# A change to a kernel

A Trainium2 kernel in raw Bass. Each change is traced through the code before it is run; then its result is given, and at the end why.

## The inputs

From the reference program:

~~~python
D_MODEL = 1024
BATCH = 1
SEQ = 1024
DEPTH = 1
CONV_WIDTH = D_MODEL
CONV_K = 3
N_Q_HEADS = 16
N_KV_HEADS = 4
HEAD_DIM = 64
ATTN_WIDTH = N_Q_HEADS * HEAD_DIM
KV_WIDTH = N_KV_HEADS * HEAD_DIM
WINDOW = 128
BLOCK = 128
N_BRANCHES = 2
EPS = 1e-6
NEG_INF = -1e30
IN_SIZES = (CONV_WIDTH, CONV_WIDTH, CONV_WIDTH, CONV_WIDTH,
            ATTN_WIDTH, KV_WIDTH, KV_WIDTH, ATTN_WIDTH,
            N_BRANCHES * D_MODEL)
IN_COLS = sum(IN_SIZES)
SPLIT_POINTS = tuple(int(c) for c in np.cumsum(IN_SIZES)[:-1])
N_MEM = 256
MIX_WIDTH = D_MODEL
POOL_WIDTH = MIX_WIDTH // 2
POOL_GROUPS = 4
POOL_GROUP_DIM = POOL_WIDTH // POOL_GROUPS
POOL_WINDOWS = (2, 4, 8, 16)
GLA_VALUE_WIDTH = MIX_WIDTH - POOL_WIDTH
GLA_KEY_WIDTH = GLA_VALUE_WIDTH // 2
GLA_HEADS = 4
GLA_DK = GLA_KEY_WIDTH // GLA_HEADS
GLA_DV = GLA_VALUE_WIDTH // GLA_HEADS
GLA_GATE_RANK = 16
GLA_GATE_NORMALIZER = 16.0
GLA_CHUNK = 64
OFF_Q = POOL_WIDTH
OFF_K = OFF_Q + GLA_KEY_WIDTH
XATTN_HEADS = 4
def setup_inputs(seed=0):
    out = dict(first_inputs(seed))
    for name, value in second_inputs(seed + 1).items():
        if name != "x":
            out[name + "_2"] = value
    return out
def setup_inputs(seed=0):
    import zlib
    import numpy as np
    out = dict(_drawn_inputs(seed))
    spreads = {}
    factors = {'q_norm_g': 8.0,
     'k_norm_g': 8.0,
     'sinks': 25.643,
     'gate_b': 8.0,
     'gk_b_2': 3.309,
     'gla_norm_w_2': 3.01,
     'norm_xattn_w_2': 8.0,
     'norm_mem_w_2': 7.201,
     'ffn_conv_b_2': 46.766,
     'norm_ffn_w_2': 8.0}
    for name, (base, spread) in spreads.items():
        noise = np.random.default_rng([zlib.crc32(name.encode()), seed]).standard_normal(out[name].shape)
        drawn = base * np.exp(spread * noise) if base else spread * noise
        out[name] = __import__('jax').numpy.asarray(drawn.astype(out[name].dtype))
    for name, factor in factors.items():
        out[name] = (out[name] * factor).astype(out[name].dtype)
    return out
~~~

## The kernel

This version passes the check below. Parts that the changes do not touch are left out, as marked.

~~~python
from contextlib import ExitStack
import concourse.bass as bass
from concourse import mybir
F32 = mybir.dt.float32
F32R = mybir.dt.float32r
U32 = mybir.dt.uint32
ALU = mybir.AluOpType
ACT = mybir.ActivationFunctionType
AX_X = mybir.AxisListType.X
P = 128
D = 1024
S = 1024
KT = D // P
HALF = 512
NB = S // P
# ... lines 16 to 25 left out
FF_GROUPS = (8, 8, 6)
# ... lines 27 to 52 left out
T_FF = T_XO + 8
PLAIN = 3
T_DN = T_FF + 2 * PLAIN
T_LAST = T_DN + 16
# ... lines 57 to 70 left out
class Tally:
# ... lines 72 to 76 left out
    def add(self, ins):
        self.n += 1
        ins.then_inc(self.sem, 1)
# ... lines 80 to 89 left out
def hybrid_then_mixer_kernel(nc, x, norm_g, w_in, conv_w, q_norm_g, k_norm_g, sinks, w_conv_out, w_attn_out,
# ... lines 91 to 95 left out
    with ctx:
# ... lines 97 to 103 left out
        A, B, C, DD, E = (base0 + n * BIG for n in range(5))
        WRING = base0 + 5 * BIG
        def at(name, shape, dtype, offset):
            size = 4
            for n in shape[1:]:
                size *= n
            assert offset + size <= end0, (name, offset + size - end0)
            return nc.alloc_sbuf_tensor_at(name, shape, dtype, offset=offset)
# ... lines 112 to 123 left out
        R = keep("R", [P, S], F32)
# ... lines 125 to 229 left out
        mraw = at("mem_raw", [P, 2, D], F32, C + 16384)
# ... lines 231 to 242 left out
        HK = KT // 2
        G0, G1 = T_FF % 2, 1 - T_FF % 2
        slot_at = {"a11": WRING + (2 + G0) * wbytes, "s3": WRING + (4 + G0) * wbytes,
                   "s2": WRING + (2 + G1) * wbytes, "a12": WRING + (4 + G1) * wbytes,
                   "s1": E + 16384, "a22": E + 20480, "s4": E + 24576}
        ahi = {n: at(f"{n}_hi", [P, HK, P], F32R, a) for n, a in slot_at.items()}
# ... lines 249 to 254 stand in the diff
        traw = {n: at(f"{n}_raw", [P, HK, HALF], F32, a + 8192) for n, a in t_at.items()}
        traw["t4"] = at("t4_raw", [P, HK, HALF], F32, E + 20480)
        bx = [at(f"form_term{n}", [P, HALF], F32, a) for n, a in enumerate((TMP + 12352, late - 1536))]
        u2 = at("ffn_u", [P, 2, S + 2], F32, TMP)
        ug, uv = u2[:, 0, :], u2[:, 1, :]
# ... lines 260 to 266 left out
        y = at("y", [P, NB, D], F32, B)
        gfin = at("gfin", [P, D], F32, C)
        ojunk = at("out_squares", [P, NB, P], F32, C + 4 * D)
        HB = NB // 2
        osq = at("out_square_sums", [P, NB, KT], F32, C + 8 * D)
        osum, oroot, oinv = (at(name, [P, NB], F32, C + 8 * D + 1024 + 32 * n)
# ... lines 273 to 275 left out
        bank = [ctx.enter_context(nc.psum_tensor(f"bank{n}", [P, 2, HALF], F32)) for n in range(4)]
        def ps(n):
            return bank[n // 2][:, n % 2, :]
# ... lines 279 to 285 left out
        s_wlo = sem("weights_lo")
        s_acc = sem("acc_ready")
        s_free = sem("acc_free")
# ... lines 289 to 348 left out
        s_ft = sem("out_transposed")
        s_fc = sem("out_copied")
        s_store = sem("out_stored")
# ... lines 352 to 405 left out
        s_alo = sem("weight_forms_lo")
# ... lines 407 to 416 left out
        s_out_squared = sem("out_squared")
        s_out_normed = [sem(f"out_normed{n}") for n in range(2)]
# ... lines 419 to 438 left out
        def x4_form(name, k):
            k0, h = {"b11": (0, 0), "b21": (HK, 0), "b22": (HK, 1), "t4": (0, 1)}[name]
# ... lines 441 to 459 left out
        def _(sp):
            def load(t, slot, src):
                if not isinstance(t, int) or t >= 2:
                    sp.wait_ge(s_wlo, t - 1)
                k = src.shape[1]
                sp.dma_start(wraw[slot][:, 0:k, :], src).then_inc(s_w[slot], 16)
# ... lines 466 to 472 left out
            def load_x(n):
                b, c = slice(n // 2 * 4, n // 2 * 4 + 4), slice(n % 2 * HALF, (n % 2 + 1) * HALF)
                sp.dma_start(xraw[:, b, c], x_v[:, b, c]).then_inc(s_x[n], 16)
# ... lines 476 to 481 left out
            for f in range(KT):
                sp.wait_ge(s_xc, f + 5)
                sp.dma_start(spill_v[:, f, :], xt32[:, f, :]).then_inc(s_spill, 16)
# ... lines 485 to 507 left out
            for j in range(len(X_TILES) + KT):
                t = T_XQ + j
                if j < len(X_TILES):
                    kind, n = X_TILES[j]
                    if kind == "o":
                        h, half = VO[n]
                        wo_h = xattn_wo_2[0][h * XD:(h + 1) * XD, half * HALF:(half + 1) * HALF]
                        if t >= 2:
                            sp.wait_ge(s_wlo, t - 1)
# ... lines 517 to 520 left out
                else:
                    f = j - len(X_TILES)
                    for m in range(2):
                        sp.wait_ge(s_vo_stored[m], 64 if f < 4 else 128)
# ... lines 525 to 528 left out
            def load_gate(p):
                sp.dma_start(wraw[G0][:, :, :], gate_of(p + PLAIN)).then_inc(s_w[G0], 16)
            def load_value(p):
                sp.dma_start(wraw[G1][:, :, :], gate_of(p + (PLAIN + FF_TILES))).then_inc(s_w[G1], 16)
            def store_f(n):
                sp.wait_ge(s_ffn_prod, n + 1)
                sp.dma_start(f_spill[:, cut(n, 1), :].rearrange("p a n -> p (a n)"), yv[:, :]).then_inc(s_fst, 16)
            def load_f(n):
                if n >= 4:
                    sp.wait_ge(s_ffn_hi, n - 3)
                sp.dma_start(fraw[n][:, :], f_spill[:, n, :]).then_inc(s_x[n % 4], 16)
            def next_pair(p, stored=None, last=False):
                sp.wait_ge(s_as, 4 * p + 4)
                sp.wait_ge(s_alo, 7 * p + 3)
                if last:
                    load(T_DN, T_DN % 2, wd[:, :, 0, :])
# ... lines 545 to 548 left out
                sp.wait_ge(s_alo, 7 * p + 6)
                if last:
                    load(T_DN + 1, (T_DN + 1) % 2, wd[:, :, 1, :])
# ... lines 552 to 560 left out
            sp.wait_ge(s_wlo, T_DN - 1)
            load_gate(0)
            sp.wait_ge(s_wlo, T_DN)
# ... lines 564 to 567 left out
            with sp.Fori(2, LASTP) as i:
# ... lines 569 to 571 left out
            for r, done in enumerate((3, 3, 4, 7)):
                sp.wait_ge(s_m, 7 * LASTP + done)
                for n in (2 * r, 2 * r + 1):
                    if n == 0:
                        sp.wait_ge(s_fst, 16 * 8)
# ... lines 577 to 579 left out
            load(T_DN + 2, T_DN % 2, wd[:, :, 2, :])
            store_f(FF_TILES - 1)
            load(T_DN + 3, (T_DN + 1) % 2, wd[:, :, 3, :])
            loads(T_DN + 4, 4, (wd, 4, 2), (wd, 5, 2))
            wd = tiles(ffn_w_down_2[0, 8 * P:16 * P, :])
            loads(T_DN + 8, 8, (wd, 0, 2), (wd, 1, 2))
            wd = tiles(ffn_w_down_2[0, 16 * P:FF_TILES * P, :])
            for r in range(2):
# ... lines 588 to 596 stand in the diff
            built.link(pool.memset(ident[:, :], 0.0))
            built.link(pool.affine_select(out=ident[:, :], in_=ident[:, :], compare_op=ALU.not_equal, fill=1.0,
                                          base=0, pattern=[[-1, P]], channel_multiplier=1))
            built.link(pool.memset(eps[:, :], EPS))
            built.link(pool.memset(ones[:, :], 1.0))
            built.link(pool.memset(head_ones[:, :], 0.0))
# ... lines 603 to 624 left out
            for dst, src in late:
                pool.dma_start(dst, src).then_inc(s_par2, 16)
            def sum_squares(n, f, buf):
# ... lines 628 to 632 left out
                else:
                    pool.wait_ge(s_sum, f + 8 * n)
                    pool.tensor_tensor(ssum[:, :], ssum[:, :], sq[buf][:, :], ALU.add).then_inc(s_sum, 1)
# ... lines 636 to 648 left out
            pool.wait_ge(s_acc, 2 * T_YA)
            for h in range(2):
                for n in range(4):
                    at_ = (slice(0, P), slice(2 * n, 2 * n + 2), slice(h * HALF, (h + 1) * HALF))
                    pool.dma_start(yc32[at_], conv_spill[at_]).then_inc(s_conv_back[4 * h + n], 16)
            pool.wait_ge(s_acc, 2 * T_WO)
# ... lines 655 to 662 left out
            pool.wait_ge(s_acc, 2 * T_P)
# ... lines 664 to 667 left out
            pool.wait_ge(s_acc, 2 * T_XQ)
# ... lines 669 to 681 left out
            pool.wait_ge(s_acc, 2 * T_LAST)
# ... lines 683 to 685 left out
        def _(pe):
            def each(sem, base):
                return lambda k, h: None if h else (sem, base + k + 1)
            def dense(t, slot, hi, lo, k_tiles=KT, ready=None, banks=None):
                pe.wait_ge(s_wlo, t + 1)
                for h in range(2):
# ... lines 692 to 703 left out
                    last.then_inc(s_acc, 1)
# ... lines 705 to 739 left out
            def key_step(t, n):
                h, k = n // KT, n % KT
                pe.wait_ge(s_wlo, t + 1)
# ... lines 743 to 747 left out
                if k == KT - 1:
                    last.then_inc(s_acc, 1)
# ... lines 750 to 890 left out
            pe.wait_ge(s_wlo, T_GL + 1)
            for h in range(2):
# ... lines 893 to 898 left out
                last.then_inc(s_acc, 1)
# ... lines 900 to 983 left out
            def part(t, h, acc, hi, lo, sem, value):
                slot = t % 2
                pe.wait_ge(s_wlo, t + 1)
# ... lines 987 to 992 left out
                last.then_inc(s_acc, 1)
# ... lines 994 to 1031 left out
            def mem_tile(t, slot):
                pe.wait_ge(s_wlo, t + 1)
# ... lines 1034 to 1039 left out
                last.then_inc(s_acc, 2)
            def mem_v_out(t, slot, n):
                h = VO[n][0]
                pe.wait_ge(s_wlo, t + 1)
                pe.wait_ge(s_free, 2 * (T_XQ + X_TILES.index(("v", 2 * h + 1)) + 1))
                for a in range(2):
# ... lines 1046 to 1052 left out
                    last.then_inc(s_acc, 1)
# ... lines 1054 to 1104 left out
            def first_out(h):
                t, slot = T_XO, T_XO % 2
                pe.wait_ge(s_wlo, t + 1)
# ... lines 1108 to 1115 left out
                last.then_inc(s_acc, 1)
# ... lines 1117 to 1136 left out
            def form_product(a, b, to, p, q, inc=1):
                onto = (a, b) not in (("a11", "b11"), ("s1", "t1"))
                first = isinstance(p, int) and p == 0
                pe.wait_ge(s_alo, 7 * p + (WEIGHT_ORDER.index(a) + 1))
# ... lines 1141 to 1143 left out
                for k in range(HK):
# ... lines 1145 to 1149 left out
                    last = pe.matmul(o, alo[a][:, k, :], xh, start=False, stop=(k == HK - 1), skip_group_check=True)
                last.then_inc(s_m, inc)
            def form_step(p, q, first=False, last=False):
                if not last:
                    form_product("s1", "t1", "z", p, q)
                pe.wait_ge(s_cp, 3 * p + 1)
                form_product("s2", "t2", "y", p, q)
                form_product(*(("s1", "t1", "z") if last else ("a12", "b21", "x")), p, q)
                pe.wait_ge(s_cp, 3 * p + 2)
                form_product("s3", "t3", "y", p, q)
                if last:
                    form_product("a12", "b21", "x", p, q)
                else:
                    if not first:
                        pe.wait_ge(s_c, 4 * p - 2)
                    form_product("a11", "b11", "x", p + 1, 1 - q)
# ... lines 1166 to 1169 left out
            form_product("a11", "b11", "x", 0, 0)
            form_step(0, 0, first=True)
# ... lines 1172 to 1176 left out
            def down_tile(t, slot, n0):
                pe.wait_ge(s_wlo, t + 1)
                for h in range(2):
# ... lines 1180 to 1186 left out
                    last.then_inc(s_acc, 1)
            def first_down_tile():
                slot = T_DN % 2
                pe.wait_ge(s_wlo, T_DN + 1)
                for ks in (range(0, 6), range(6, 8)):
                    for h in range(2):
# ... lines 1193 to 1198 left out
                        if ks[-1] == 7:
                            last.then_inc(s_acc, 1)
            first_down_tile()
            down_tile(T_DN + 1, (T_DN + 1) % 2, 0)
            with pe.Fori(1, 4) as i:
                for j in range(2):
                    down_tile(2 * i + (T_DN + j), (T_DN + j) % 2, 0)
            with pe.Fori(4, 8) as i:
                for j in range(2):
# ... lines 1208 to 1224 stand in the diff
                    xh, xl = fhi[m][:, h * HALF:(h + 1) * HALF], flo[m][:, h * HALF:(h + 1) * HALF]
                    pe.matmul(ps(2 * slot + h), whi[slot][:, k, :], xh, start=(k == 0), stop=False)
# ... lines 1227 to 1248 stand in the diff
        @block.scalar
        def _(act):
            def split(t, slot):
                act.wait_ge(s_w[slot], 16 * (t // 2 + 1) + (16 * FORM_PAIRS if t >= T_DN else 0))
                if t >= 2:
                    act.wait_ge(s_acc, 2 * (t - 1))
                n, m = 4 if T_W2P <= t < T_XQ else KT, 16 if t == T_GL else P
                act.activation(whi[slot][:, 0:n, 0:m], wraw[slot][:, 0:n, 0:m], ACT.Copy).then_inc(s_whi, 1)
            def split_at(i, m, t0):
                slot = t0 % 2
                act.wait_ge(s_w[slot], i * (8 * m) + 16 * (t0 // 2 + 1))
                act.wait_ge(s_acc, i * (2 * m) + 2 * (t0 - 1))
                act.activation(whi[slot][:, :, :], wraw[slot][:, :, :], ACT.Copy).then_inc(s_whi, 1)
            def root(n):
                for h in range(2):
                    act.wait_ge(s_ms, 2 * n + h + 1)
                    act.activation(ps(4 + h), ps(4 + h), ACT.Sqrt, bias=eps[:, 0:1], scale=1.0 / D)\
                        .then_inc(s_rs, 1)
            n_par = [0]
            def par(dst, src):
                act.dma_start(dst, src).then_inc(s_par if n_par[0] else s_par1, 16)
# ... lines 1270 to 1273 left out
            for name, n in PARAM_ROWS:
                src = named[name]
                src = src.rearrange("a b (t n) -> (a b t) n", n=P) if name == "conv_w" \
                    else src.rearrange("a (t n) -> (a t) n", n=P)
                par(rows[PCOL[name]:PCOL[name] + n, 0, :], src)
# ... lines 1279 to 1291 left out
            for n in range(2 * KT):
                h, f = n // KT, n % KT
                half = slice(h * HALF, (h + 1) * HALF)
# ... lines 1295 to 1305 left out
                if n == KT + 3 or n == 2 * KT - 1:
                    b = n - KT - 3
                    act.wait_ge(s_sq, b + 4)
                    act.activation(xroot[:, b:b + 4], xss[:, b:b + 4], ACT.Sqrt, bias=eps[:, 0:1],
                                   scale=1.0 / D).then_inc(s_rs, 1)
            act.wait_ge(s_acc, 3)
# ... lines 1312 to 1320 left out
            def q_square(n, h):
                t = Q_TILES[n]
                act.wait_ge(s_acc, 2 * t + h + 1)
# ... lines 1324 to 1344 left out
            def query_root(i):
                act.wait_ge(s_qvar, i + 1)
                part = rq[:, :, i, :, :].rearrange("p b h s -> p b (h s)")
                act.activation(part, part, ACT.Sqrt, bias=eps[:, 0:1], scale=1.0 / DH).then_inc(s_qrs, 1)
# ... lines 1349 to 1599 left out
            def x_q_hi(j, h):
                t, n = T_XQ + j, X_TILES[j][1]
                act.wait_ge(s_acc, 2 * t + h + 1)
                act.activation(xqhi[:, n, h * HALF:(h + 1) * HALF], ps(2 * (t % 2) + h), ACT.Copy).then_inc(s_xq_hi, 1)
            def x_tile(j):
# ... lines 1605 to 1610 left out
                if kind == "k":
                    act.wait_ge(s_acc, 2 * t + 2)
                    act.activation(mkhi[:, n, :], ps(2 * slot)[:, 0:MEM], ACT.Copy).then_inc(s_mem_k_hi_ready, 1)
                    split(t + 2, slot)
                if kind == "v":
                    act.wait_ge(s_acc, 2 * t + 2)
                    act.activation(mvhi[:, n, :], ps(2 * slot)[:, 0:MEM], ACT.Copy).then_inc(s_mem_v_hi_ready, 1)
                    split(t + 2, slot)
                if kind == "o":
# ... lines 1620 to 1624 left out
                    for a in range(2):
                        act.wait_ge(s_acc, 2 * t + a + 1)
# ... lines 1627 to 1638 left out
            act.activation(xroot3[:, :], ps(4)[:, 0:NB], ACT.Sqrt, bias=eps[:, 0:1], scale=1.0 / D).then_inc(s_rs, 2)
# ... lines 1640 to 1664 left out
            def x_turned_hi(u):
                h, j = u // 4, u % 4
                act.wait_ge(s_x_turned, u + 1)
                if u == 4 * XHEADS - 4:
                    act.wait_ge(s_acc, 2 * T_XO)
# ... lines 1670 to 1693 left out
            def square_result(n):
                h, f = n // KT, n % KT
                act.wait_ge(s_ft, n + 1)
                if n >= 2:
                    act.wait_ge(s_out_squared, n - 1)
                for j in range(HB):
                    last = act.activation(ojunk[:, HB * (n % 2) + j, :], ps(4 + n % 4)[:, j * P:(j + 1) * P],
                                          ACT.Square, accum_out=osq[:, HB * h + j, f:f + 1])
                last.then_inc(s_out_squared, 1)
            def result_root(h):
                blocks = slice(HB * h, HB * h + HB)
                act.wait_ge(s_out_summed, h + 1)
                act.activation(oroot[:, blocks], osum[:, blocks], ACT.Sqrt, bias=eps[:, 0:1], scale=1.0 / D)\
                    .then_inc(s_krs, 1)
            def result_norm(b):
                act.wait_ge(s_out_inverse, b // HB + 1)
                act.activation(y[:, b, :], y[:, b, :], ACT.Copy, scale=oinv[:, b:b + 1]).then_inc(s_out_normed[1], 1)
            root(3)
            def weight_hi(name, p, free=None):
                n = WEIGHT_ORDER.index(name)
                first = isinstance(p, int) and p == 0
                src = {"a11": wraw[G0][:, 0:HK, :], "a12": wraw[G0][:, HK:KT, :], "a22": wraw[G1][:, HK:KT, :]}.get(name)
                if src is None:
# ... lines 1717 to 1722 stand in the diff
                if first:
                    if name == "a11":
                        act.wait_ge(s_acc, 2 * (T_DN - 1))
                    if name == "a12":
                        act.wait_ge(s_acc, 2 * T_DN)
                    if name in ("a22", "s4"):
                        act.wait_ge(s_xlo, 40)
                elif name == "a11":
                    act.wait_ge(s_m, 1 if isinstance(p, int) and p == 1 else 7 * p - 8)
                elif name in ("a12", "a22", "s4"):
                    act.wait_ge(s_m, 7 * p + {"a12": -3, "a22": 0, "s4": 1}[name])
                act.activation(ahi[name][:, :, :], src, ACT.Copy).then_inc(s_ahi, 1)
# ... lines 1735 to 1742 left out
            def form_hi(name, k, n):
                act.wait_ge(s_braw, 4 * k + n)
                to = form_of(name, k)[0]
                act.activation(to, traw[name][:, k, :], ACT.Copy).then_inc(s_xhi, 1)
# ... lines 1747 to 1763 left out
            act.wait_ge(s_acc, 2 * T_FF)
            for n in range(PLAIN):
# ... lines 1766 to 1768 left out
                else:
                    weight_hi("a11", 0)
                act.wait_ge(s_free, 2 * t + 2)
                tap0(n, ug, yg, 0)
                if n + 1 == PLAIN:
                    weight_hi("s1", 0)
# ... lines 1775 to 1841 left out
            act.wait_ge(s_acc, 2 * T_DN)
# ... lines 1843 to 1845 left out
            act.wait_ge(s_free, 2 * T_DN)
# ... lines 1847 to 1869 left out
            act.wait_ge(s_acc, 2 * (T_DN + 8))
# ... lines 1871 to 1894 left out
        def _(dve):
            order = Tally(dve, s_dve)
            def split(t, slot):
                dve.wait_ge(s_whi, t + 1)
                n = 4 if isinstance(t, int) and T_W2P <= t < T_XQ else KT
                if isinstance(t, int) and t == T_GL:
                    dve.tensor_tensor(whi[slot][:, :, 16:32], wraw[slot][:, :, 0:16],
                                      whi[slot][:, :, 0:16].bitcast(F32), ALU.subtract).then_inc(s_wlo, 1)
                    return
                dve.tensor_tensor(wlo[slot][:, 0:n, :], wraw[slot][:, 0:n, :], whi[slot][:, 0:n, :].bitcast(F32),
                                  ALU.subtract).then_inc(s_wlo, 1)
            def evac(t, h, slot, dst, parts=(0, P), bank_at=None):
                dve.wait_ge(s_acc, 2 * t + (h + 1))
                lo, hi = parts
                acc = ps(2 * slot + h if bank_at is None else bank_at)
                ins = dve.tensor_tensor(dst, acc[lo:hi, :], R[lo:hi, h * HALF:(h + 1) * HALF], ALU.mult)
# ... lines 1911 to 1945 left out
            def keys(t, h):
                dve.wait_ge(s_acc, 2 * h + t + 1)
# ... lines 1948 to 1970 left out
            def q_evac(n, h):
                t, i, q, j = Q_TILES[n], n // 4, 64 * (n % 4 // 2), n % 2
                dve.wait_ge(s_qsq, 2 * n + h + 1)
                for s in range(2):
                    ins = evac(t, h, t % 2, q32[q:q + 64, i, 2 * j + s, h * HALF:(h + 1) * HALF], (64 * s, 64 * s + 64))
                ins.then_inc(s_free, 1)
# ... lines 1977 to 1990 left out
            def q_square_lo(n):
                dve.wait_ge(s_qsq_hi, n + 1)
                dve.tensor_tensor(qsq_lo[n % 2][:, :], qsq[n % 2][:, :], qsq_hi[n % 2][:, :].bitcast(F32),
                                  ALU.subtract).then_inc(s_qsq_lo, 1)
# ... lines 1995 to 2002 left out
            def query_inverse(i):
                dve.wait_ge(s_qrs, i + 1)
                part = rq[:, :, i, :, :].rearrange("p b h s -> p b (h s)")
                order.link(dve.reciprocal(part, part))
                order.link(dve.tensor_scalar(part, part, float(DH) ** -0.5, None, ALU.mult))
            def value_lo(c):
                dve.wait_ge(s_v, c + 1)
                blocks = vst[:, 1 + 2 * c:3 + 2 * c, :, :]
                dve.tensor_tensor(blocks[:, :, :, DH:P], ps(V_BANKS[c]).rearrange("p (b g n) -> p b g n", b=2, g=KV),
                                  blocks[:, :, :, 0:DH].bitcast(F32), ALU.subtract).then_inc(s_vlo, 1)
# ... lines 2013 to 2036 left out
            def unit_lo(b, g):
# ... lines 2038 to 2040 left out
                dve.tensor_tensor(qlo[g % 2][q:q + 64, :].rearrange("p (h n) -> p h n", h=4), q32[q:q + 64, g // 2, :, cur],
                                  qhd[g % 2][q:q + 64, :].bitcast(F32).rearrange("p (h n) -> p h n", h=4),
                                  ALU.subtract).then_inc(s_plo, 1)
# ... lines 2044 to 2149 left out
            for i in range(2):
                for jj in range(4):
# ... lines 2152 to 2165 left out
                    dve.tensor_tensor(olo[:, fs, :].rearrange("p a n -> p (a n)"), zo[:, :],
                                      ohi[:, fs, :].rearrange("p a n -> p (a n)").bitcast(F32),
                                      ALU.subtract).then_inc(s_zlo, 1)
            def branch(t0, n0, last):
                def merge(i, h):
                    dve.wait_ge(s_gt, i * 2 + (n0 + h + 1))
                    dve.wait_ge(s_acc, i * 4 + (2 * t0 + 2 + h + 1))
# ... lines 2173 to 2177 left out
                    if last:
                        dve.scalar_tensor_tensor(out=m, in0=h1[:, :], scalar=0.5, in1=m, op0=ALU.mult,
                                                 op1=ALU.add).then_inc(s_mg, 1)
# ... lines 2181 to 2186 left out
                def conv_lo(h):
                    half = slice(h * HALF, (h + 1) * HALF)
                    for f in range(KT):
                        dve.wait_ge(s_chi, KT * h + f + 1)
                        dve.tensor_tensor(olo[:, f, half], yc32[:, f, half], ohi[:, f, half].bitcast(F32),
                                          ALU.subtract).then_inc(s_clo, 1)
# ... lines 2193 to 2226 left out
            def residual(n, t0, hi, lo, g):
                with dve.Fori(0, 4) as i:
                    for j in range(2):
# ... lines 2230 to 2233 left out
                        for h in range(2):
                            dve.wait_ge(s_acc, 2 * t + (h + 1))
                            r = resid[:, bass.ds(f, 1), h * HALF:(h + 1) * HALF].rearrange("p a n -> p (a n)")
                            dve.tensor_tensor(r, ps(2 * slot + h), r, ALU.add).then_inc(s_free, 1)
# ... lines 2238 to 2243 left out
            for g, w in enumerate(POOL_WINDOWS):
# ... lines 2245 to 2249 left out
                src, step, bufs = pool32[:, g, :], 1, (pa, pb)
                while step < w:
# ... lines 2252 to 2254 left out
                    src, step, bufs = dst, 2 * step, bufs[::-1]
# ... lines 2256 to 2276 left out
            def log_gates(m):
                b = PCOL["gk_b_2"] + m
                for h in range(2):
# ... lines 2280 to 2283 left out
                    dve.scalar_tensor_tensor(out=ghalf[:, :], in0=gsum[:, half], scalar=2.0, in1=gk[:, m, half],
                                             op0=ALU.mult, op1=ALU.subtract).then_inc(s_gl_min, 1)
# ... lines 2286 to 2381 left out
            def gla_lo(b):
                dve.wait_ge(s_gla_hi, b + 1)
                blk = slice(b * P, (b + 1) * P)
                dve.tensor_tensor(glalo[:, :, blk], go[b % 3][:, :, :], glahi[:, :, blk].bitcast(F32),
                                  ALU.subtract).then_inc(s_gla_lo, 1)
            def pooled_lo(g):
                dve.wait_ge(s_concat_hi, g + 1)
                dve.tensor_tensor(plo[:, g, :], pool32[:, g, :], phi[:, g, :].bitcast(F32),
                                  ALU.subtract).then_inc(s_concat_lo, 1)
            def add_result(t, f, h, acc):
                dve.wait_ge(s_acc, 2 * t + (h + 1))
                r = resid[:, f, h * HALF:(h + 1) * HALF]
                dve.tensor_tensor(r, acc, r, ALU.add).then_inc(s_free, 1)
# ... lines 2395 to 2433 left out
            def x_tile(j):
# ... lines 2435 to 2444 left out
                if kind == "k":
                    dve.wait_ge(s_mem_k_hi_ready, n + 1)
                    dve.tensor_tensor(mklo[:, n, :], ps(2 * slot)[:, 0:MEM], mkhi[:, n, :].bitcast(F32),
                                      ALU.subtract).then_inc(s_free, 2)
                if kind == "v":
                    dve.wait_ge(s_mem_v_hi_ready, n + 1)
                    dve.tensor_tensor(mvlo[:, n, :], ps(2 * slot)[:, 0:MEM], mvhi[:, n, :].bitcast(F32),
                                      ALU.subtract).then_inc(s_free, 2)
# ... lines 2453 to 2466 left out
            for c in range(4):
                dve.wait_ge(s_mem_hi_ready, c + 1)
                for f in range(2 * c, 2 * c + 2):
                    g = PCOL["norm_mem_w_2"] + f
                    last = dve.scalar_tensor_tensor(out=mtlo[:, f, :], in0=ps(4 + c)[:, (f % 2) * MEM:(f % 2 + 1) * MEM],
                                                    scalar=pcol[:, g:g + 1], in1=mthi[:, f, :].bitcast(F32),
                                                    op0=ALU.mult, op1=ALU.subtract)
# ... lines 2474 to 2493 left out
            def x_turned_lo(u):
                h, j = u // 4, u % 4
                dve.wait_ge(s_x_pt_hi, u + 1)
                toks = slice(j * MEM, (j + 1) * MEM)
                dve.tensor_tensor(xplo[:, 2 * h:2 * h + 2, toks], ps(6 + j % 2).rearrange("p (a n) -> p a n", a=2),
                                  xphi[:, 2 * h:2 * h + 2, toks].bitcast(F32), ALU.subtract).then_inc(s_x_pt_lo, 1)
# ... lines 2500 to 2517 left out
            def weight_sum(name, p):
                g, v = wraw[G0], wraw[G1]
                a11, a12, a21, a22 = g[:, 0:HK, :], g[:, HK:KT, :], v[:, 0:HK, :], v[:, HK:KT, :]
                to = araw[name][:, :, :]
                first = isinstance(p, int) and p == 0
                if name == "s1":
# ... lines 2524 to 2529 stand in the diff
                    if first:
                        dve.wait_ge(s_acc, 2 * T_DN)
# ... lines 2532 to 2538 stand in the diff
                    else:
                        dve.wait_ge(s_braw, 16)
                    dve.wait_ge(s_as, 4 * p + 2)
                    ins = dve.tensor_tensor(to, a12, araw["s2"][:, :, :], ALU.subtract)
                if name == "s3":
                    if first:
                        dve.wait_ge(s_acc, 2 * (T_DN - 1))
                        dve.wait_ge(s_w[G0], W_PAIR[G0])
                    else:
                        dve.wait_ge(s_m, 7 * p - 2)
                    ins = dve.tensor_tensor(to, a11, a21, ALU.subtract)
                ins.then_inc(s_as, 1)
            def weight_lo(name, p):
# ... lines 2552 to 2563 stand in the diff
                g = PCOL["norm_ffn_w_2"] + f
                dve.scalar_tensor_tensor(out=to, in0=resid[:, f, h * HALF:(h + 1) * HALF], scalar=pcol[:, g:g + 1],
                                         in1=b, op0=ALU.mult, op1=ALU.subtract).then_inc(s_braw, 1)
            def form_lo(name, k, n):
                dve.wait_ge(s_xhi, 24 + n)
                hi, lo = form_of(name, k)
                dve.tensor_tensor(lo, traw[name][:, k, :], hi.bitcast(F32), ALU.subtract).then_inc(s_xlo, 1)
            chunks = [0]
            def t_forms(k):
# ... lines 2573 to 2577 left out
                form_sum(traw["t2"][:, k, :], HK + k, 1, traw["t1"][:, k, :])
                dve.wait_ge(s_braw, m + 2)
                form_sum(traw["t4"][:, k, :], HK + k, 0, traw["t2"][:, k, :])
                dve.wait_ge(s_bu, 2 * chunks[0])
                form_sum(traw["t3"][:, k, :], HK + k, 1, bx[1][:, :])
# ... lines 2583 to 2586 left out
            def taps(n, u, dst, c, m):
                dve.wait_ge(s_tap0, 2 * n + m)
                col = [pcol[:, cut(n + (c + FFW + 2 * FF_TILES * j), 1)] for j in range(3)]
                order.link(dve.scalar_tensor_tensor(out=dst[:, :], in0=u[:, 1:1 + S], scalar=col[1], in1=dst[:, :],
                                                    op0=ALU.mult, op1=ALU.add))
                dve.scalar_tensor_tensor(out=dst[:, :], in0=u[:, 2:2 + S], scalar=col[2], in1=dst[:, :],
                                         op0=ALU.mult, op1=ALU.add).then_inc(s_tap, 1)
# ... lines 2594 to 2597 left out
            for n in range(PLAIN):
                t = T_FF + 2 * n
                if n:
                    dve.wait_ge(s_tap, 2 * n - 1)
                for h in range(2):
                    evac(t, h, G0, ug[:, 2 + h * HALF:2 + (h + 1) * HALF]).then_inc(s_free, 1)
                if n + 1 < PLAIN:
                    split(t + 2, G0)
                taps(n, ug, yg, 0, 1)
# ... lines 2607 to 2620 stand in the diff
                        evac(t + 1, h, G1, uv[:, 2 + h * HALF:2 + (h + 1) * HALF]).then_inc(s_free, 1)
                else:
                    if n:
                        dve.wait_ge(s_tap, 2 * n)
                    for h in range(2):
                        evac(t + 1, h, G1, uv[:, 2 + h * HALF:2 + (h + 1) * HALF]).then_inc(s_free, 1)
# ... lines 2627 to 2632 left out
            def c12(p, q):
                dve.wait_ge(s_m, 7 * p + 8)
                hi = slice(2 + HALF, 2 + S)
                dve.tensor_tensor(ug[:, hi], ps(FORM_BANKS[q]["z"]), vb[:, :], ALU.add).then_inc(s_c, 1)
# ... lines 2637 to 2641 left out
            def c22(p, q):
                dve.wait_ge(s_cp, 3 * p + 3)
                u = uv[:, 2 + HALF:2 + S]
                dve.tensor_tensor(u, ps(FORM_BANKS[q]["z"]), u, ALU.add).then_inc(s_c, 1)
# ... lines 2646 to 2651 left out
            def f_lo(n):
                dve.wait_ge(s_ffn_hi, n + 1)
                dve.tensor_tensor(flo[n][:, :], fraw[n][:, :], fhi[n][:, :].bitcast(F32), ALU.subtract)\
                    .then_inc(s_ffn_lo, 1)
            def form_step(p, q, first=False, last=False):
                n = p + (PLAIN - 1)
                if not first:
                    c12(p - 1, 1 - q)
                    normed_hi(p - 1)
                weight_lo("s4", p)
                if not last:
                    weight_lo("a11", p + 1)
                if first:
# ... lines 2665 to 2667 left out
                if not first:
                    taps(n, uv, yv, FF_TILES, 1)
                if not last:
                    weight_sum("s1", p + 1)
                if not first:
                    taps(n, ug, yg, 0, 2)
                if not last:
                    weight_sum("s2", p + 1)
                    weight_lo("s1", p + 1)
                    weight_sum("s4", p + 1)
                    weight_lo("a12", p + 1)
                if not first:
                    c22(p, q)
                if last:
                    split(T_DN, T_DN % 2)
                    f_lo(0)
                    f_lo(1)
                if not last:
                    weight_sum("s3", p + 1)
                    weight_lo("s2", p + 1)
                if not first:
                    product(n)
                if not last:
                    weight_lo("s3", p + 1)
# ... lines 2692 to 2697 left out
                if not last:
                    weight_lo("a22", p + 1)
                else:
                    split(T_DN + 1, (T_DN + 1) % 2)
            for k in range(HK):
                form_lo("t4", k, 12 + k + 1)
            weight_lo("s3", 0)
            weight_lo("a22", 0)
            form_step(0, 0, first=True)
# ... lines 2707 to 2720 left out
            for n in range(16):
                t = T_DN + n
                for h in range(2):
                    dve.wait_ge(s_acc, 2 * t + h + 1)
                    r = resid[:, n % KT, h * HALF:(h + 1) * HALF]
                    dve.tensor_tensor(r, ps(2 * (t % 2) + h), r, ALU.add).then_inc(s_free, 1)
                split(t + 2, t % 2)
                if 8 + n < FF_TILES:
# ... lines 2729 to 2741 stand in the diff
                dve.wait_ge(s_krs, h + 5)
# ... lines 2743 to 2750 stand in the diff
                h, f = n // KT, n % KT
# ... lines 2752 to 2758 stand in the diff
                    scale_result(n - 1)
                if n == KT:
                    result_sum(0)
                if n == KT + 1:
                    result_inverse(0)
                    result_norm(0)
                if n == KT + 2:
                    result_norm(2)
# ... lines 2767 to 2773 stand in the diff
        'mem_2', 'norm_mix_w_2', 'w_in_2', 'pool_w_2', 'pool_scale_2', 'gk_w2_2', 'gk_b_2', 'gla_norm_w_2', 'w_out_2',
        'norm_xattn_w_2', 'norm_mem_w_2', 'xattn_wq_2', 'xattn_wkv_2', 'xattn_wo_2', 'norm_ffn_w_2', 'ffn_w_up_2',
        'ffn_conv_w_2', 'ffn_conv_b_2', 'ffn_w_down_2', 'norm_final_w_2']
_OUTS = [((1, 1024, 1024), 'float32')]
def kernel(**inputs):
# ... lines 2779 to 2794 left out
~~~

## The check

Each version is built for the chip and then run in the instruction-level simulator with its race detector on. The run must end, and the outputs must be finite and agree with the reference within bounds. A version can fail by a data race, a semaphore race, a deadlock, NaN or inf, wrong values, a read of memory that it has not written, or a refusal by the build. The simulator fills memory that was never written with NaN and refuses most reads of bytes that still belong to an earlier tile.

## Change 1, to the kernel above

~~~diff
--- before.py
+++ after.py
@@ -249,6 +249,7 @@
         alo = {n: at(f"{n}_lo", [P, HK, P], F32R, a + 2048) for n, a in slot_at.items()}
         araw = {n: at(f"{n}_raw", [P, HK, P], F32, slot_at[n] + 2048) for n in ("s1", "s2", "s3")}
         araw["s4"] = at("s4_raw", [P, HK, P], F32, TMP + 12352)
+        s1_first = at("s1_first_raw", [P, HK, P], F32, slot_at["s3"])
         t_at = {"t1": A, "t2": A + 16384, "t3": E}
         thi = {n: at(f"{n}_hi", [P, HK, HALF], F32R, a) for n, a in t_at.items()}
         tlo = {n: at(f"{n}_lo", [P, HK, HALF], F32R, a + 8192) for n, a in t_at.items()}
@@ -588,9 +589,15 @@
                 loads(T_LAST + 8 * r, 8, (wd, 0, 2), (wd, 1, 2))
             out_v = out[0].rearrange("(b p) d -> p b d", p=P)
             for b in range(NB):
-                sp.wait_ge(s_out_normed[b % 2], b // 2 + 1)
-                sp.dma_start(out_v[:, b, :], y[:, b, :]).then_inc(s_store, 16)
-            sp.wait_ge(s_store, 16 * NB)
+                if b == HB:
+                    for n in range(2):
+                        part = slice(n * HALF, (n + 1) * HALF)
+                        sp.wait_ge(s_out_normed[0], 3 + n)
+                        sp.dma_start(out_v[:, b, part], y[:, b, part]).then_inc(s_store, 16)
+                else:
+                    sp.wait_ge(s_out_normed[b % 2], 5 if b == 6 else b // 2 + 1)
+                    sp.dma_start(out_v[:, b, :], y[:, b, :]).then_inc(s_store, 16)
+            sp.wait_ge(s_store, 16 * (NB + 1))
         @block.gpsimd
         def _(pool):
             built = Tally(pool, s_const)
@@ -1208,17 +1215,19 @@
                     down_tile(2 * i + (T_DN + j), (T_DN + j) % 2, 8)
             def turn_result(n):
                 h, f = n // KT, n % KT
-                pe.wait_ge(s_free, 2 * (T_LAST + n) + 2)
+                pe.wait_ge(s_free, 2 * (T_LAST + n) + (1 if n == 2 * KT - 1 else 2))
                 if n >= 4:
                     pe.wait_ge(s_fc, n - 3)
                 for j in range(HB):
                     b = HB * h + j
+                    if n == 2 * KT - 1 and j == 2:
+                        pe.wait_ge(s_free, 2 * (T_LAST + n) + 2)
                     last = pe.transpose(ps(4 + n % 4)[:, j * P:(j + 1) * P], resid[:, f, b * P:(b + 1) * P],
                                         ident[:, :])
                 last.then_inc(s_ft, 1)
-            def last_steps(n, k0, k1):
+            def last_steps(n):
                 t, h, slot = T_LAST + n, n // KT, (T_LAST + n) % 2
-                for k in range(k0, k1):
+                for k in range(FF_GROUPS[-1]):
                     m = FF_TILES - FF_GROUPS[-1] + k
                     if n % KT == 0:
                         pe.wait_ge(s_ffn_lo, m + 1)
@@ -1227,22 +1236,11 @@
                     pe.matmul(ps(2 * slot + h), whi[slot][:, k, :], xl, start=False, stop=False)
                     last = pe.matmul(ps(2 * slot + h), wlo[slot][:, k, :], xh, start=False,
                                      stop=(k == FF_GROUPS[-1] - 1))
-                if k1 == FF_GROUPS[-1]:
-                    last.then_inc(s_acc, 2)
+                last.then_inc(s_acc, 2)
             for n in range(2 * KT):
-                if n != 1:
-                    pe.wait_ge(s_wlo, T_LAST + n + 1)
-                    pe.wait_ge(s_free, 2 * (T_LAST + n) - 2)
-                if n == 0:
-                    last_steps(0, 0, FF_GROUPS[-1] - 1)
-                    pe.wait_ge(s_wlo, T_LAST + 2)
-                    pe.wait_ge(s_free, 2 * T_LAST)
-                    last_steps(1, 0, FF_GROUPS[-1] - 1)
-                    last_steps(0, FF_GROUPS[-1] - 1, FF_GROUPS[-1])
-                elif n == 1:
-                    last_steps(1, FF_GROUPS[-1] - 1, FF_GROUPS[-1])
-                else:
-                    last_steps(n, 0, FF_GROUPS[-1])
+                pe.wait_ge(s_wlo, T_LAST + n + 1)
+                pe.wait_ge(s_free, 2 * (T_LAST + n) - 2)
+                last_steps(n)
                 if n:
                     turn_result(n - 1)
             turn_result(2 * KT - 1)
@@ -1717,6 +1715,10 @@
                     ready = {"s1": 1, "s2": 2, "s4": 3, "s3": 4}
                     act.wait_ge(s_as, 4 * p + ready[name])
                     src = araw[name][:, :, :]
+                    if first and name == "s1":
+                        src = s1_first[:, :, :]
+                    if first and name == "s3":
+                        act.wait_ge(s_alo, 2)
                 else:
                     at_ = G1 if name == "a22" else G0
                     act.wait_ge(s_w[at_], 16 * p + W_PAIR[at_])
@@ -2524,6 +2526,9 @@
                     dve.wait_ge(s_w[G1], 16 * p + W_PAIR[G1])
                     if not first:
                         dve.wait_ge(s_m, 7 * p - 5)
+                    else:
+                        dve.wait_ge(s_acc, 2 * (T_DN - 1))
+                        to = s1_first[:, :, :]
                     ins = dve.tensor_tensor(to, a21, a22, ALU.add)
                 if name == "s2":
                     dve.wait_ge(s_w[G0], 16 * p + W_PAIR[G0])
@@ -2532,7 +2537,8 @@
                     else:
                         dve.wait_ge(s_m, 7 * p - 4)
                     dve.wait_ge(s_as, 4 * p + 1)
-                    ins = dve.tensor_tensor(to, araw["s1"][:, :, :], a11, ALU.subtract)
+                    s1 = s1_first if first else araw["s1"]
+                    ins = dve.tensor_tensor(to, s1[:, :, :], a11, ALU.subtract)
                 if name == "s4":
                     if not first:
                         dve.wait_ge(s_alo, 7 * p)
@@ -2552,12 +2558,12 @@
                 src = {"a11": wraw[G0][:, 0:HK, :], "a12": wraw[G0][:, HK:KT, :], "a22": wraw[G1][:, HK:KT, :]}.get(name)
                 first = isinstance(p, int) and p == 0
                 dve.wait_ge(s_ahi, 7 * p + (WEIGHT_ORDER.index(name) + 1))
-                if name == "s1":
+                if name == "s1" and not first:
                     dve.wait_ge(s_as, 4 * p + 2)
                 if name == "s2":
                     dve.wait_ge(s_as, 4 * p + 3)
                 if src is None:
-                    src = araw[name][:, :, :]
+                    src = s1_first[:, :, :] if first and name == "s1" else araw[name][:, :, :]
                 dve.tensor_tensor(alo[name][:, :, :], src, ahi[name][:, :, :].bitcast(F32), ALU.subtract)\
                     .then_inc(s_alo, 1)
             def form_sum(to, f, h, b):
@@ -2607,14 +2613,14 @@
                 if n + 1 == PLAIN:
                     weight_lo("a11", 0)
                     weight_sum("s1", 0)
+                    weight_lo("s1", 0)
                 if n:
                     t_forms(2 * n - 1)
                 if n + 1 == PLAIN:
                     weight_sum("s2", 0)
-                    weight_lo("s1", 0)
                     weight_sum("s4", 0)
+                    weight_lo("s2", 0)
                     weight_lo("a12", 0)
-                    weight_lo("s2", 0)
                     weight_sum("s3", 0)
                     dve.wait_ge(s_tap, 2 * n)
                     for h in range(2):
@@ -2729,13 +2735,17 @@
                     f_lo(8 + n)
             def scale_result(n):
                 h, f = n // KT, n % KT
-                dve.wait_ge(s_out_squared, n + 1)
+                if n == 2 * KT - 1:
+                    dve.wait_ge(s_ft, n + 1)
+                else:
+                    dve.wait_ge(s_out_squared, n + 1)
                 dve.tensor_tensor(y[:, HB * h:HB * h + HB, f * P:(f + 1) * P],
                                   ps(4 + n % 4).rearrange("p (b n) -> p b n", b=HB),
                                   gfin[:, f * P:(f + 1) * P].rearrange("p (a n) -> p a n", a=1)
                                   .broadcast_to([P, HB, P]), ALU.mult).then_inc(s_fc, 1)
             def result_sum(h):
                 blocks = slice(HB * h, HB * h + HB)
+                dve.wait_ge(s_out_squared, KT * (h + 1))
                 dve.tensor_reduce(osum[:, blocks], osq[:, blocks, :], AX_X, ALU.add).then_inc(s_out_summed, 1)
             def result_inverse(h):
                 blocks = slice(HB * h, HB * h + HB)
@@ -2743,8 +2753,8 @@
                 dve.reciprocal(oinv[:, blocks], oroot[:, blocks]).then_inc(s_out_inverse, 1)
                 dve.wait_ge(s_out_inverse, h + 1)
                 dve.wait_ge(s_fc, KT * (h + 1))
-            def result_norm(b):
-                dve.tensor_scalar(y[:, b, :], y[:, b, :], oinv[:, b:b + 1], None, ALU.mult)\
+            def result_norm(b, part=slice(0, D)):
+                dve.tensor_scalar(y[:, b, part], y[:, b, part], oinv[:, b:b + 1], None, ALU.mult)\
                     .then_inc(s_out_normed[0], 1)
             dve.wait_ge(s_gk_loaded, 48)
             for n in range(2 * KT):
@@ -2752,7 +2762,12 @@
                 tt, sl = T_LAST + n, (T_LAST + n) % 2
                 dve.wait_ge(s_acc, 2 * tt + 2)
                 r = resid[:, f, h * HALF:(h + 1) * HALF]
-                dve.tensor_tensor(r, ps(2 * sl + h), r, ALU.add).then_inc(s_free, 2)
+                if n < 2 * KT - 1:
+                    dve.tensor_tensor(r, ps(2 * sl + h), r, ALU.add).then_inc(s_free, 2)
+                else:
+                    for part in (slice(0, 2 * P), slice(2 * P, HALF)):
+                        dve.tensor_tensor(r[:, part], ps(2 * sl + h)[:, part], r[:, part], ALU.add)\
+                            .then_inc(s_free, 1)
                 if n + 2 < 2 * KT:
                     split(tt + 2, sl)
                 if n:
@@ -2767,7 +2782,8 @@
             scale_result(2 * KT - 1)
             result_sum(1)
             result_inverse(1)
-            result_norm(4)
+            result_norm(4, slice(0, HALF))
+            result_norm(4, slice(HALF, D))
             result_norm(6)
 N_PAR, N_PAR2 = len(PARAM_ROWS), 3 + 1 + 4
 _INS = ['x', 'norm_g', 'w_in', 'conv_w', 'q_norm_g', 'k_norm_g', 'sinks', 'w_conv_out', 'w_attn_out', 'gate_b', 'w_out',
~~~

### Trace

1. The hunks, in order.
   - `s1_first`: a new F32 name, [128, 4, 128], 2048 bytes, at `slot_at["s3"]`. These are the bytes of `ahi["s3"]`.
   - SP output: block 4 is stored in two halves. The waits on `s_out_normed[0]` change, and the total on `s_store` becomes 16*9.
   - PE `turn_result`: for n=15, a split wait on `s_free`.
   - PE `last_steps`: the interleaving of tiles 0 and 1 is dropped.
   - ACT `weight_hi`: for p=0, "s1" reads `s1_first`, and "s3" waits `s_alo` 2.
   - DVE `weight_sum` and `weight_lo`: for p=0 they use `s1_first`. The order of the low parts changes.
   - DVE tail: `scale_result(15)` waits on `s_ft` instead of `s_out_squared`; `result_sum` gains a wait; `result_norm` takes a column part; the n=15 addition is split in two.

2. Are the bytes of `s1_first` free when written? Slot s3 is `WRING + (4 + G0) * wbytes`. Read as ring order raw, hi, lo, this is the low buffer of slot G0, last used by plain gate tile T_FF+4 = T_DN-2. The new wait is `dve.wait_ge(s_acc, 2 * (T_DN - 1))`. Two increments per tile make that value mean that tile T_DN-2 has finished, so PE no longer reads the buffer. The DVE already evacuated that tile at the head of the same trip, so the wait cannot hang.

3. Who reads `s1_first` before it is overwritten? `ahi["s3"]` is the overwriting write, by ACT. The readers are:
   - ACT's own s1 copy, earlier on the same engine and covered by `act.wait_ge(s_alo, 2)`, since the DVE's low part of s1 first waits for that copy through `s_ahi`;
   - DVE `weight_lo("s1", 0)`, covered by `act.wait_ge(s_alo, 2)`, since a11 and s1 are the first two low parts;
   - `weight_sum("s2", 0)`, covered by the s3 wait `s_as` 4, which is above s2's count of 2.

   `araw["s3"]` starts 2048 bytes further on and does not overlap. The write of `s1_first` reaches the ACT copy through `s_as` 1, the low part through `s_ahi`, and s2 through `s_as` 1. The read and write sides close.

4. Can `weight_lo("s1", 0)`, now ahead of `t_forms(3)`, hang? It needs ACT's s1 copy. The printed ACT order is `tap0(n, ug, yg, 0)` and then `weight_hi("s1", 0)`. The DVE has passed `taps(n, ug, yg, 0, 1)`, which waited for that tap0, so ACT's next step is the s1 copy, which waits only for `s_as` 1. It proceeds. The dropped wait `s_as` 4p+2 protected `araw["s1"]`, which shares bytes with `alo["s1"]`; at p=0 the raw sum lies elsewhere, so nothing is lost.

5. Low parts at p=0 now go a11, s1, s2, a12, while the steady loop goes a11, s1, ..., a12, s2. `WEIGHT_ORDER` is left out; next_pair's reuse of the gate buffer after 7p+3 suggests a12 is third and s2 fourth. Does `s_alo` 3 now release something early?
   - PE: the s2 product precedes the a12 product. With that order s2 waits for 4, which covers both; with the other order a12 itself waits for 4. Either is safe.
   - SP: `next_pair(0)` waits `s_as` 4 and `s_alo` 3. The fourth sum, s3, is issued after `weight_lo("a12", 0)` on the DVE, whose queue is strict FIFO with its start held by the pipe drain. Its increment follows a12's low part.
   - `weight_lo("s2", 0)` follows `weight_sum("s4", 0)`, so its `s_as` 3 is met; its ACT inputs are those the old adjacent pair needed. No cycle appears.

6. PE tail with t = T_LAST+n. The wait `s_free` 2t-2 means that tile t-2 is evacuated, the previous user of that slot. For n=0 it is tile T_LAST-2, for n=1 tile T_LAST-1, for n=15 the tile of n=13. `s_wlo` t+1 is the split of tile t. At n=0 the groups k=0..5 use m=16..21 and wait `s_ffn_lo` up to 22, and `f_lo(21)` is issued at n=13 of the earlier DVE loop. `last.then_inc(s_acc, 2)` now always runs. This closes.

7. The split addition at n=15. Before it `s_free` is 2(T_LAST+15). The first addition covers columns 0..255 of the half and gives +1; the second covers 256..511 and gives +2. Transposes j=0,1 read tokens 512..767, the first part; j=2 waits for +2. PE reads and DVE writes are disjoint in SBUF, and PE writes bank 7 while the DVE reads one of banks 0..3. This closes.

8. Output counts. DVE norms give `s_out_normed[0]` 1, 2, 3, 4, 5 for block 0, block 2, both halves of 4, and block 6. SP waits 1, 2, 3 and 4, then 5 for block 6. The odd blocks wait 1..4 on the other semaphore. There are 7 whole stores and 2 halves, so 16*9 = 16*(NB+1). This matches.

9. `scale_result(15)`. The line is now `dve.wait_ge(s_ft, n + 1)`, so it starts once `s_ft` is 16. It reads `ps(4 + n % 4)` = ps(7), a full bank on all partitions. ACT's `square_result(15)` waits for the same `act.wait_ge(s_ft, n + 1)` and `s_out_squared` 14, and reads the same ps(7) in four pieces. What separates the two engines?
   - The DVE's preceding `scale_result(14)` waits `s_out_squared` 15, which is square 14 and not square 15.
   - Square 15 is released by `s_ft` 16 alone, and nothing in it waits for `s_fc` 16.
   - The new `dve.wait_ge(s_out_squared, KT * (h + 1))` stands in `result_sum(1)`, after `scale_result(15)`.

   So the two reads of bank 7 are unordered.

10. Does a pair of reads matter? As data it does not: neither changes the bank, and the destinations `y` and `ojunk`/`osq` differ. The Trainium skill's PSUM page says otherwise about the bank: ScalarE and VectorE may not access one bank in the same quadrant at once, reads against reads included, and the hardware raises `PSUM_COLLISION` with wrong data instead of stalling. For n up to 14 the wait for `s_out_squared` n+1 keeps the engines apart; at n=15 that separation is removed. In the other printed uses, such as `q_evac` with `s_qsq`, the DVE read waits for ACT's read.

11. Data dependencies after it hold: `result_sum(1)` waits for all 16 squares before reading `osq`, and `result_inverse` waits `s_fc` 16. No NaN, missing write or hang follows.

12. Weighing. The weight reordering, `s1_first`, the PE simplification and the store counts all close. The remaining fault is the unordered ACT and DVE access to PSUM bank 7 in steps 9 and 10. It breaks the chip's bank rule, but both sides are reads, so a detector that looks only for conflicting data would let it through. The forecast is a PSUM bank conflict at the last output tile, with real doubt about whether read against read is reported.

Verdict before the run: it fails with a data race (chance of passing: 45 in 100).

### Result

The version failed with a data race.

~~~text
PsumBankConflict: PSUM bank conflict (core 0): DVE READ(bank3) and the earlier Activation READ(bank3) both use PSUM bank 7, partitions 0-31, and nothing orders them: the earlier instruction is Activation instruction #1416 and engine DVE is only synchronized with Activation instructions through #1414.
Prior Instruction I-12167 : ACT Activation out=[dt.float32@out_squares_289_set+640:[[1024, 128], [1, 128]], dt.float32@out_square_sums_290_set+47:[[64, 128], [1, 1]]] in=[dt.float32@bank3_set+640:[[1024, 128], [1, 128]], 0, 1, 0] func=ActivationFunctionType.Square 
Current Instruction I-15245 : DVE TensorTensor wait:S[out_transposed]>=16 out=[dt.float32@y_287_set+4992:[[8192, 128], [1024, 4], [1, 128]]] in=[dt.float32@bank3_set+512:[[1024, 128], [1, 512]], dt.float32@gfin_288_set+896:[[1024, 128], [0, 4], [1, 128]]] op=AluOpType.mult  update:S[out_copied]++1
~~~

## Trying a fix

Step 9 found it. The message's DVE `wait:S[out_transposed]>=16` is `scale_result(15)`; Activation #1416 is a `Square` piece of `square_result(15)`, and DVE is ordered only through #1414. Bank 7 needs `s_out_squared` 16 first; only the `s_ft` line set it off.

~~~diff
--- before.py
+++ after.py
@@ -2736,8 +2736,5 @@
             def scale_result(n):
                 h, f = n // KT, n % KT
-                if n == 2 * KT - 1:
-                    dve.wait_ge(s_ft, n + 1)
-                else:
-                    dve.wait_ge(s_out_squared, n + 1)
+                dve.wait_ge(s_out_squared, n + 1)
                 dve.tensor_tensor(y[:, HB * h:HB * h + HB, f * P:(f + 1) * P],
                                   ps(4 + n % 4).rearrange("p (b n) -> p b n", b=HB),
~~~

The last piece of `square_result(15)` raises `s_out_squared` to 16, so the DVE read of bank 7 follows all four ACT reads. No cycle arises: that square waits only for `s_ft` 16 and `s_out_squared` 14, neither of which needs `s_fc` 16. No count changes, and the added wait in `result_sum` becomes redundant. The remaining risk is a fault in the final normalisation or split stores, hidden by the early stop; the counts in step 8 hold, so passing is likely. Chance of passing: 92 in 100.

The patched version passed the check.

The pass confirms that ordering the last scaling behind the last square cures the fault; on a chip the patched version was not run. The patch adds no more order than the other tiles have. It gives up one part of the change, the early start of `scale_result(15)` beside the squares, and leaves the wait in `result_sum` redundant. The run tested the remaining hunks together, so none is proven alone.

## Why change 1 failed

The Trainium skill's PSUM page decides the case: two engines may not access one bank and quadrant at once, reads against reads included. Before the change, `dve.wait_ge(s_out_squared, n + 1)` kept ScalarE and VectorE apart for all 16 tiles. On a chip an overlap raises `PSUM_COLLISION` and mostly returns wrong data, so harm is likely there (not run).

The trace in hindsight. The forecast was right, by the right cause: step 9 found the missing order and step 10 the read-against-read rule. Step 9's phrase that square 15 "is released by `s_ft` 16 alone" passes over the wait for `s_out_squared` 14 that the same step names; that wait is met earlier, because `scale_result(13)`, which waits for that count, precedes the additions of n=15 on the DVE. Step 5's "held by the pipe drain" claims too much: by the Trainium skill's VectorE page, a Vector instruction whose operands start in the same quadrants as those before it is not held so, and the argument there rests on the queue order alone.

The failing run settles the doubt of step 12: the checker does report two reads. The patched version keeps the `s1_first`, PE and store hunks and passes, which supports steps 2 to 8. Steps 2 and 5 rested on a guessed ring layout and on the left-out `WEIGHT_ORDER`.

To carry over. When a change drops a wait that kept one engine's access to PSUM behind another's, check what still orders the two; accesses by two engines to one bank and quadrant need an order even when both are reads.
